# A change to a kernel

A Trainium2 kernel in raw Bass. Each change is traced through the code before it is run; then its result is given, and at the end why.

## The inputs

From the reference program:

~~~python
D_MODEL = 1024
BATCH = 1
SEQ = 512
DEPTH = 1
DEC_BATCH = 1
DEC_SEQ = 2048
PAST_LEN = 128
MIX_WIDTH = D_MODEL
FOURIER_WIDTH = D_MODEL // 2
N_FOURIER_GROUPS = 4
FOURIER_GROUP = FOURIER_WIDTH // N_FOURIER_GROUPS
HEAD_DIM = 64
N_HEADS = (MIX_WIDTH - FOURIER_WIDTH) // HEAD_DIM
N_KV_HEADS = 2
Q_PER_KV = N_HEADS // N_KV_HEADS
ATTN_WIDTH = N_HEADS * HEAD_DIM
KV_WIDTH = N_KV_HEADS * HEAD_DIM
IN_WIDTH = FOURIER_WIDTH + ATTN_WIDTH + 2 * KV_WIDTH
WINDOW = 128
BLOCK = 128
D_FF = 4 * D_MODEL
LN_EPS = 1e-5
DEEPNORM_ALPHA = (2.0 * DEPTH) ** 0.25
DEEPNORM_BETA = (8.0 * DEPTH) ** -0.25
NEG_BIG = -1e30
kernel_name = 'hymba_fnet_swa_alibi_deepnorm_encoder'
_drawn_inputs = setup_inputs
def setup_inputs(seed: int = 0) -> dict:
    key = jax.random.key(seed)
    ks = jax.random.split(key, 16)
    f32 = jnp.float32
    nrm = lambda k, shape, s: jax.random.normal(k, shape, f32) * s
    return {
        'x_prompt': nrm(ks[0], (BATCH, SEQ, D_MODEL), 1.0),
        'x_sample': nrm(ks[1], (DEC_BATCH, DEC_SEQ, D_MODEL), 1.0),
        'ln_emb_g': 1.0 + nrm(ks[2], (D_MODEL,), 0.02),
        'ln_emb_b': nrm(ks[3], (D_MODEL,), 0.02),
        'w_in': nrm(ks[4], (DEPTH, D_MODEL, IN_WIDTH), D_MODEL ** -0.5),
        'w_fourier': nrm(ks[5], (DEPTH, N_FOURIER_GROUPS, FOURIER_GROUP, FOURIER_GROUP), FOURIER_GROUP ** -0.5),
        'sink_logits': nrm(ks[6], (DEPTH, N_HEADS), 0.5),
        'w_out': nrm(ks[7], (DEPTH, MIX_WIDTH, D_MODEL), DEEPNORM_BETA * MIX_WIDTH ** -0.5),
        'ln_mix_g': 1.0 + nrm(ks[8], (DEPTH, D_MODEL), 0.02),
        'ln_mix_b': nrm(ks[9], (DEPTH, D_MODEL), 0.02),
        'w_ff1': nrm(ks[10], (DEPTH, D_MODEL, D_FF), D_MODEL ** -0.5),
        'w_ff2': nrm(ks[11], (DEPTH, D_FF, D_MODEL), DEEPNORM_BETA * D_FF ** -0.5),
        'ln_ffn_g': 1.0 + nrm(ks[12], (DEPTH, D_MODEL), 0.02),
        'ln_ffn_b': nrm(ks[13], (DEPTH, D_MODEL), 0.02),
    }
def setup_inputs(seed=0):
    import zlib
    import numpy as np
    out = dict(_drawn_inputs(seed))
    spreads = {}
    factors = {'ln_emb_b': 2.796,
     'sink_logits': 8.0,
     'ln_mix_g': 7.653,
     'ln_mix_b': 7.287,
     'ln_ffn_g': 8.284,
     'ln_ffn_b': 7.924}
    for name, (base, spread) in spreads.items():
        noise = np.random.default_rng([zlib.crc32(name.encode()), seed]).standard_normal(out[name].shape)
        drawn = base * np.exp(spread * noise) if base else spread * noise
        out[name] = __import__('jax').numpy.asarray(drawn.astype(out[name].dtype))
    for name, factor in factors.items():
        out[name] = (out[name] * factor).astype(out[name].dtype)
    return out
~~~

## The kernel

This version passes the check below. Parts that the changes do not touch are left out, as marked.

~~~python
import itertools
import math
from contextlib import ExitStack
import numpy as np
import concourse.bass as bass
from concourse import mybir
F32 = mybir.dt.float32
F32R = mybir.dt.float32r
ACT = mybir.ActivationFunctionType
ALU = mybir.AluOpType
P = 128
D = 1024
KT = D // P
SEQS = ((0, 512), (512, 2048))
TOK = sum(s for _, s in SEQS)
GRP = 512
NG = TOK // GRP
TPG = GRP // P
NT = TOK // P
FOUR = 512
NFG = 4
FOURIER_HALF = P // 2
HD = 64
NH = 8
# ... lines 25 to 29 left out
FROW = VROW + NKV * HD
UNITS = IN_W // P
# ... lines 32 to 34 left out
QSCALE = -1.0 / math.sqrt(HD)
# ... lines 36 to 49 left out
def split_mm(tensor, out, w_hi, w_lo, m_hi, m_lo, first, last, again=False):
# ... lines 51 to 56 left out
class Phase:
    def __init__(self, nc, ctx, phase, held):
        self.nc, self.ctx, self.phase, self.held, self.used = nc, ctx, phase, held, []
# ... lines 60 to 64 left out
    def sb(self, name, shape, dt=F32):
        return self.ctx.enter_context(self.nc.sbuf_tensor(f"{self.phase}_{name}", shape, dt))
    def ps(self, name, shape):
        return self.ctx.enter_context(self.nc.psum_tensor(f"{self.phase}_{name}", shape, F32))
    def sem(self, name):
        self.used.append(self.nc.alloc_semaphore(f"{self.phase}_{name}"))
        return self.used[-1]
# ... lines 72 to 78 stand in the diff
        al = Phase(nc, ctx, "a", held)
        x_nrm = place[:, 0:TPG * D].rearrange("p (j c) -> p j c", j=TPG)
        xg_own, gain, shift = (place[:, (TPG + i) * D:(TPG + i + 1) * D] for i in range(3))
        w_raw = place[:, (TPG + 3) * D:]
# ... lines 83 to 89 left out
        stage = al.sb("stage", [P, 4, GRP])
# ... lines 91 to 96 left out
        bank = al.ps("bank", [P, 8, 512])
# ... lines 98 to 105 left out
        x_ld, x_free = al.sems("x_ld", TPG), al.sem("x_free")
        stats_done, var_done, rstd_done = al.sem("stats_done"), al.sem("var_done"), al.sem("rstd_done")
        xn_ready = al.sem("xn_ready")
# ... lines 109 to 121 stand in the diff
            return len(range(s, UNITS, 4))
        block = al.block()
        @block.sync
        def _(sp):
# ... lines 126 to 146 left out
            def store_sums(g, j):
                sp.wait_ge(quad_done, 4 * g + j + 1)
                sp.sem_inc(passed, 1)
                sp.dma_start(t_d[bass.ds((4 * g + j) * P, P), :].rearrange("p (b c) -> p b c", b=4),
                             quad[:, j % 2, :, :]).then_inc(t_st[j % 2], 16)
# ... lines 152 to 155 left out
            def store_up(p):
                sp.wait_ge(quad_done, 4 * (NG - 1) + p + 1)
# ... lines 158 to 164 stand in the diff
                if more:
# ... lines 166 to 208 stand in the diff
                for j in range(TPG):
                    pool.wait_ge(x_free, (g - 1) * TPG + j + 1)
                    pool.dma_start(x_in[:, j, :], x[bass.ds(g * GRP + j * P, P), :]).then_inc(x_ld[j], 16)
# ... lines 212 to 231 left out
        def _(dve):
# ... lines 233 to 334 left out
            for i, (raw, hi, lo) in enumerate(first_tables):
# ... lines 336 to 338 left out
                dve.wait_ge(t_raw_ld[i], 16)
                dve.tensor_copy(hi, raw)
                dve.drain()
# ... lines 342 to 348 stand in the diff
                act.sem_inc(stage_st[s], 16)
            for j in range(TPG):
                act.sem_inc(xn_st[j], 16)
# ... lines 352 to 363 left out
            def body(g, first):
                early = 3 if first else KT
                if first:
                    for k in range(early):
                        w_high_rest(k)
                for k in range(KT):
                    act.wait_ge(turned, g * KT + KT + k + 1)
                    act.copy(xt_hi[:, k, :], bank[:, k, :]).then_inc(xt_hi_done, 1)
                if first:
                    for k in range(KT):
# ... lines 374 to 384 stand in the diff
                body(g, False)
        @block.tensor
        def _(pe):
            pe.sem_inc(turned, KT)
            pe.wait_ge(ident_in, 16)
            def body(g, first):
# ... lines 391 to 398 left out
                else:
                    pe.wait_ge(xn_ready, g * TPG + TPG)
                    for k in range(KT):
                        pe.wait_ge(stage_done, g * UNITS + (k + 9 if k < UNITS - 8 else k + 1))
                        for j in range(TPG):
# ... lines 404 to 419 stand in the diff
                                      xt_lo[:, k, :], k == 0, k == KT - 1)
                    mm.then_inc(proj_done, 1)
# ... lines 422 to 425 left out
    q, half = n // 4, n // 2
# ... lines 427 to 430 left out
    first, middle = (u[:, :, at] if len(u.shape) == 3 else u[:, at:at + 1] for at in (0, size // 2))
# ... lines 432 to 435 left out
def fold_short(dve, u_short, half_fold, ends, bias):
    size = SEQS[0][1]
    halves = half_fold.rearrange("p h (i s) -> p h i s", i=4)
    parts = ((slice(0, 2), ALU.subtract), (slice(2, 4), ALU.add))
    for tiles, op in parts:
        for h, (a, b, _) in enumerate(half_sums(u_short[:, tiles, :], size, op)):
            dve.tensor_tensor(halves[:, h, tiles, :], a, b, op)
    end_terms(dve, ends, bias, 0, u_short[:, 2:4, :], size)
    dve.drain()
    to = u_short.rearrange("p i t -> p (i t)")[:, 0:1024].rearrange("p (k i s) -> p k i s", k=2, i=4)
# ... lines 446 to 454 stand in the diff
    EVEN = COUNT * STEP
# ... lines 456 to 466 left out
    ENDS = {0: 0, 3: 2, 4: 3, 5: 4, 6: 5}
    with ExitStack() as ctx:
        al = Phase(nc, ctx, "b", held)
        chan, wf, in_ld = mixing
# ... lines 471 to 477 stand in the diff
        u_left = al.sb("u_left", [P, LONG + SHORT])
# ... lines 479 to 488 stand in the diff
        U_LD = {"sine0": 32, "sine1": 32, "left_short": 64, "left": 64, "cosine0": 16, "cosine1": 16}
        turned, z_hi_done, z_split = al.sem("turned"), al.sem("z_hi_done"), al.sem("z_split")
        mix_made, mix_done = al.sem("mix_made"), al.sem("mix_done")
# ... lines 492 to 500 stand in the diff
        def y_read(n, part):
            return ([(y_act, 2 * n + part + 1)] if n in BY_ACT else []) + (
# ... lines 503 to 506 left out
        def _(sp):
            tok0, size = SEQS[1]
            tok, tok_short = slice(tok0, tok0 + size), slice(SEQS[0][0], SEQS[0][0] + SHORT)
            def rows(at, count, cols):
                return proj_d[FROW + at:FROW + at + count, cols]
            def load_sines(i, u, loaded):
                for half in range(2):
                    sp.dma_start(u[half * HD:(half + 1) * HD, :], rows(FOUR // 2 + i * P + (1 - half) * HD, HD, tok)
                                 ).then_inc(loaded, 16)
            def load_left(cols, at, loaded):
                for g in range(NFG):
# ... lines 518 to 532 stand in the diff
            sp.wait_ge(short_act, NFG)
            sp.wait_ge(short_dve, NFG)
            sp.dma_start(heads_d[0:FOUR, tok_short].rearrange("(g c) t -> c g t", c=P),
                         out[0].rearrange("p (g t) -> p g t", t=SHORT)).then_inc(out_st[0], 16)
            for g in range(NFG):
# ... lines 538 to 549 stand in the diff
        @block.vector
        def _(dve):
            def fold(n):
                dve.wait_ge(u_ld[n], U_LD[units[n]])
                size = SHORT if is_short(n) else LONG
                q, u = size // 4, place[n][:, 0:size]
                cosine = not units[n].startswith("sine")
                dve.drain()
                for h, (a, b, op) in enumerate(half_sums(u, size, ALU.add if cosine else ALU.subtract)):
                    dve.tensor_tensor(half_fold[:, h, 0:q], a, b, op)
                if cosine:
                    end_terms(dve, ends, bias, ENDS[n], u, size)
                dve.drain()
                for kind in range(2):
                    dve.tensor_tensor(folds(n)[:, kind, :], half_fold[:, 0, 0:q], half_fold[:, 1, 0:q],
                                      ALU.add if cosine == (kind == 0) else ALU.subtract).then_inc(fold_done, 1)
            def table_low(i):
                hi, lo = tables[2 + i]
                dve.wait_ge(t_hi_done, i + 1)
                dve.tensor_tensor(lo, raw_tables[i], hi.bitcast(F32), ALU.subtract).then_inc(t_split, 1)
# ... lines 570 to 607 left out
            def mirrored_long(g):
# ... lines 609 to 615 stand in the diff
                                ).then_inc(long_dve, 1)
# ... lines 617 to 625 stand in the diff
            for n in range(2, N - 1):
                fold(n + 1)
# ... lines 628 to 635 left out
        def _(act):
# ... lines 637 to 639 left out
            def z_high(n):
                w = folds(n).shape[2]
                if n >= 2:
                    act.wait_ge(summed, 2 * (n - 1))
                for kind in range(2):
# ... lines 645 to 650 stand in the diff
# ... lines 651 to 693 left out
            def straight_long(g):
# ... lines 695 to 701 stand in the diff
                act.wait_ge(mixed_long, 2 * i + 2)
# ... lines 703 to 710 stand in the diff
            z_high(3)
# ... lines 712 to 722 left out
        def _(pe):
            def turn(n):
                if n:
# ... lines 726 to 733 stand in the diff
            def sums(n, part):
                if n > 1 or n and part:
                    for sem, count in y_read(n - 1, part):
# ... lines 737 to 801 left out
            for n in range(N):
# ... lines 803 to 808 left out
# ... lines 809 to 815 stand in the diff
    PT_BACK = (2, 2, 5, 3, 3, 3, 3, 3)
    with ExitStack() as ctx:
        al = Phase(nc, ctx, "c", held)
        k_raw, vt_raw, q_raw, snk, k_ld, v_ld, q_ld, snk_in = operands
        bias = al.sb("bias", [P, NH, 3 * P])
        ka = al.sb("ka", [P, NKV, TOK], F32R)
        kb = al.sb("kb", [P, NKV, TOK], F32R)
# ... lines 823 to 828 stand in the diff
        den = al.sb("den", [P, 2, NH])
        rden = al.sb("rden", [P, 2, NH])
# ... lines 831 to 837 stand in the diff
        pv = al.ps("pv", [P, 2, NH, HD])
# ... lines 839 to 844 left out
# ... lines 845 to 851 stand in the diff
        lasts = [(t + s) // P - 1 for t, s in SEQS]
# ... lines 853 to 880 left out
            def body(b, s, kbs, nxt):
                for h in range(NH):
                    before(b, s, h, nxt)
                    step(b, s, h, kbs, nxt)
# ... lines 885 to 889 left out
        passed, passed_pool, passed_dve = al.sem("passed"), al.sem("passed_pool"), al.sem("passed_dve")
        heads_v = heads_d[FOUR:, :].rearrange("(k p) t -> p k t", p=P)
        @block.sync
        def _(sp):
            sp.dma_start(bias[:], bias_d).then_inc(bias_in, 16)
            load_w_out(sp)
            def store(b, s, kbs, nxt):
                sp.wait_ge(ot_done, b + 1)
# ... lines 898 to 905 stand in the diff
                wait(pool, q_split, b - 1)
                load_queries(pool, b, s)
# ... lines 908 to 915 left out
            def body(b, s, kbs, nxt):
                if not isinstance(b, int) or b + 2 < NB:
                    load_q(b + 2, s)
# ... lines 919 to 924 stand in the diff
        def _(dve):
# ... lines 926 to 944 left out
            def denominators(b, s):
                dve.wait_ge(sink_exp, b + 1)
                dve.tensor_tensor(den[:, s, :], esum[:, s, :], esink[:, s, :], ALU.add)
                dve.drain()
                dve.reciprocal(rden[:, s, :], den[:, s, :])
# ... lines 950 to 955 stand in the diff
                                  ).then_inc(o_nrm_done, 1)
            def sink_minus_max(b, s):
                dve.drain()
# ... lines 959 to 1084 left out
    chan = np.zeros((P, NFG, 2, P))
    for g in range(NFG):
        c = np.array(fourier_channels(g))
        ends = c == 0
# ... lines 1089 to 1110 left out
def mix_rows(n):
# ... lines 1112 to 1119 stand in the diff
        yg = place2[:, 2 * D + 4 * P:4 * D + 4 * P].rearrange("p (s c) -> p s c", s=2)
        w_hi = al.sb("w_hi", [P, KT, D], F32R)
        w_lo = al.sb("w_lo", [P, KT, D], F32R)
        h_raw, xn, h_ld, xn_ld = first_tiles
        h_hi = al.sb("h_hi", [P, 2, KT, P], F32R)
# ... lines 1125 to 1131 stand in the diff
        mv = al.sb("mv", [P, 2, 2])
# ... lines 1133 to 1139 left out
        mix_done, y_done = al.sem("mix_done"), al.sem("y_done")
# ... lines 1141 to 1147 stand in the diff
        @block.sync
        def _(sp):
            sp.dma_start(gain, ln_g.partition_broadcast(P)).then_inc(const_in, 16)
            sp.dma_start(shift, ln_b.partition_broadcast(P)).then_inc(const_in, 16)
            for n in range(NT):
# ... lines 1153 to 1158 left out
                if n == 13:
                    load_w_first(sp)
            sp.wait_ge(mixed_done, NT // 2)
# ... lines 1162 to 1168 stand in the diff
                pool.wait_ge(h_split, n - 1)
                pool.dma_start(h_raw[:, n % 2, :, :], heads_v[:, :, mix_rows(n)]).then_inc(h_ld[n % 2], 16)
# ... lines 1171 to 1179 left out
                                   ).then_inc(rstd_done, 1)
# ... lines 1181 to 1186 stand in the diff
# ... lines 1187 to 1225 left out
        def _(dve):
# ... lines 1227 to 1230 left out
                                  ALU.subtract).then_inc(h_split, 1)
# ... lines 1232 to 1237 stand in the diff
                    add = dve.scalar_tensor_tensor(y[:, s, cols], xn[:, s, cols], ALPHA, mix[:, s, h, :],
# ... lines 1239 to 1282 left out
        def _(pe):
# ... lines 1284 to 1310 left out
            for n in range(2, NT):
                product(n)
# ... lines 1313 to 1319 stand in the diff
    BANK = {"P1": 0, "P2": 0, "P6": 1, "P7": 1, "P5": 2, "P3": 2, "P4": 3}
    with ExitStack() as ctx:
        al = Phase(nc, ctx, "u", held)
        x_hi = al.sb("x_hi", [P, NPROD, 4, 4, P], F32R)
        x_first, w_raw, x_first_ld, w_ld, (p1, u3, c22, h, h_sum) = first
        NFIRST = len(x_first_ld)
# ... lines 1326 to 1334 left out
        bank = al.ps("bank", [P, 2, 4, 512])
        x_ld = [*x_first_ld, *al.sems("x_ld", NPROD - NFIRST)]
# ... lines 1337 to 1347 left out
        passed = al.sem("passed")
        block = al.block()
        LAST = len(UP_GROUPS) - 1
# ... lines 1351 to 1381 left out
            def store_sums(g, n, p):
                size, col = UP_GROUPS[g][1], first_pair(g) * P
                sp.wait_ge(h_summed, n + 2)
                sp.sem_inc(passed, 1)
                sp.dma_start(h_d[3:7, bass.ds(p * P, P), col:col + size].rearrange("s p c -> p s c"),
                             h_sum[:, :, 0:size]).then_inc(h_sum_st, 16)
            def body(g, p, s, start, end):
                n = g * NP + p
                sp.wait_ge(wb_split, n + 1)
                sp.sem_inc(passed, 1)
                if (g or start) and not end:
                    load_w_sums(p + 1)
                elif end and g < LAST:
                    if g == 0:
                        sp.wait_ge(w_sum_st, 16 * (NP - 2))
                    load_w_sums(0)
                if not end:
                    if not (g == LAST and isinstance(p, int) and p == NP - 2):
                        load_w(n + 2, s, 0 if isinstance(p, int) and p == NP - 2 else p + 2)
                    else:
                        sp.wait_ge(h_st[11], 16 * (NP + 1))
                        load_down(sp, s)
                elif g < LAST:
                    load_w(n + 2, s, 1)
                else:
                    load_down(sp, s)
                if not start:
                    store_sums(g, n - 1, p - 1)
                elif g:
                    store_sums(g - 1, n - 1, NP - 1)
                for c in (11, 22, 21):
                    store_h(g, n, c, p)
                    if c == 11 and g == 0 and not start and not end:
                        store_w_sums(n + 1, p + 1)
            load_w_sums(0)
            pairs(sp, body)
        @block.gpsimd
# ... lines 1419 to 1424 stand in the diff
                    pool.dma_start(x_slot(x_lo, g, j), xb_d[q:first_pair(g + 1), :, j, :].rearrange("q p c -> p q c")
                                   ).then_inc(x_ld[j], 16)
# ... lines 1427 to 1523 left out
        def _(act):
# ... lines 1525 to 1591 left out
            for c in c_read:
                act.sem_inc(c_read[c], 1)
                if c != 12:
                    act.sem_inc(h_st[c], 16)
            act.sem_inc(h_summed, 1)
# ... lines 1597 to 1602 stand in the diff
            pairs(act, body)
# ... lines 1604 to 1661 left out
    LAST = len(UP_GROUPS) - 1
# ... lines 1663 to 1668 left out
        al = Phase(nc, ctx, "e", held)
# ... lines 1670 to 1685 left out
        bank = al.ps("bank", [P, 2, 4, 512])
        const_in, const_set = al.sem("const_in"), al.sem("const_set")
        h, h_sum, h_st, h_sum_st = last_pair
# ... lines 1689 to 1894 left out
def build(nc, d, s, y):
    held = []
    with ExitStack() as ctx:
        ident = ctx.enter_context(nc.sbuf_tensor("ac_ident", [P, P], F32))
        snk = ctx.enter_context(nc.sbuf_tensor("c_snk", [P, NH], F32))
        ctx.enter_context(nc.sbuf_tensor("pad", [P, 24], F32))
        vt_raw = ctx.enter_context(nc.sbuf_tensor("c_vt_raw", [P, TOK], F32))
        wf = vt_raw[:, 0:NFG * P].rearrange("p (g d) -> p g d", d=P)
        chan = vt_raw[:, NFG * P:3 * NFG * P].rearrange("p (g i r) -> p g i r", i=2, r=P)
        q_raw = ctx.enter_context(nc.sbuf_tensor("c_q_raw", [P, 2, NH, P], F32))
        k_raw = ctx.enter_context(nc.sbuf_tensor("c_k_raw", [P, NKV, TOK], F32))
        u_short = q_raw[:].rearrange("p s h t -> p (s h t)").rearrange("p (i t) -> p i t", t=SEQS[0][1])
        u_short_ld = nc.alloc_semaphore("b_u_short_ld")
        wide = [d[f"table{i}"].shape[1] for i in range(2)]
        keys_flat = k_raw[:].rearrange("p v t -> p (v t)")
        long_raw = [keys_flat[:, i * wide[1]:(i + 1) * wide[1]] for i in range(2)]
        table_raw = [keys_flat[:, 2 * wide[1]:2 * wide[1] + wide[0]], *long_raw, *long_raw]
        t_raw_ld = [nc.alloc_semaphore(f"b_t_raw_ld{i}") for i in range(5)]
        in_ld, snk_in, v_ld = (nc.alloc_semaphore(name) for name in ("b_in_ld", "c_snk_in", "c_v_ld"))
        k_ld = [nc.alloc_semaphore(f"c_k_ld{g}") for g in range(NG)]
# ... lines 1915 to 1918 left out
        def load_short_unit(sp):
            tok = slice(SEQS[0][0], SEQS[0][0] + SEQS[0][1])
            sines = s["proj"][FROW + FOUR // 2:FROW + FOUR, tok].rearrange("(i c) t -> c i t", c=P)
            for half in range(2):
                sp.dma_start(u_short[half * HD:(half + 1) * HD, 0:2, :], sines[(1 - half) * HD:(2 - half) * HD, :, :]
# ... lines 1924 to 1929 stand in the diff
        with ExitStack() as over:
            for i, width in enumerate((wide[0], wide[1], wide[1])):
                if i == 2:
                    at = 2 * (wide[0] + wide[1])
                    rest = over.enter_context(nc.sbuf_tensor("b_folding", [P, (TPG + 3) * D - at], F32))
                tile = over.enter_context(nc.sbuf_tensor(f"b_table{i}", [P, 2, width], F32R))
                split_tables.append((tile[:, 0, :], tile[:, 1, :]))
        half_fold = rest[:, 0:1024].rearrange("p (h s) -> p h s", h=2)
        ends, bias = (rest[:, 1024 + i * 12:1036 + i * 12].rearrange("p (e k) -> p e k", k=2) for i in range(2))
        parts = ctx.enter_context(ExitStack())
        place_ab = parts.enter_context(nc.sbuf_tensor("ab_place", [P, (TPG + 3) * D + 4 * IN_W], F32))
# ... lines 1941 to 1950 stand in the diff
                    tok = slice(g * GRP, (g + 1) * GRP)
# ... lines 1952 to 1956 left out
            def load_queries(pool, b, slot=None):
                slot = b if slot is None else slot
# ... lines 1959 to 1966 stand in the diff
            keys = k_raw[:].rearrange("p v t -> p (v t)")
            w_raw = [tile.rearrange("p (b c) -> p b c", b=4) for tile in (
# ... lines 1969 to 1972 left out
# ... lines 1973 to 1978 stand in the diff
                                 ).then_inc(w_ld[p], 16)
            def load_x_first(pool):
# ... lines 1981 to 1983 left out
            with ExitStack() as mixing:
# ... lines 1985 to 1994 left out
                def load_w_out(sp):
                    for k in range(KT):
# ... lines 1997 to 2005 stand in the diff
            raw_first = [tile.rearrange("p b c -> p (b c)")[:, half * D:(half + 1) * D] for tile in w_raw for half in range(2)]
# ... lines 2007 to 2013 stand in the diff
# ... lines 2014 to 2039 left out
~~~

## The check

Each version is built for the chip and then run in the instruction-level simulator with its race detector on. The run must end, and the outputs must be finite and agree with the reference within bounds. A version can fail by a data race, a semaphore race, a deadlock, NaN or inf, wrong values, a read of memory that it has not written, or a refusal by the build. The simulator fills memory that was never written with NaN and refuses most reads of bytes that still belong to an earlier tile.

## Change 1, to the kernel above

~~~diff
--- before.py
+++ after.py
@@ -72,7 +72,7 @@
     def sems(self, name, n):
         return [self.sem(f"{name}{i}") for i in range(n)]
 def embed_project(nc, held, x, ln_g, ln_b, w_in, ident, ident_d, xn_d, proj_d, w2_d, t_d, w1_d, ws_d, k_raw, place, load_mixing,
-                  load_short_unit, load_table, short_parts):
+                  load_short_unit, load_sine_unit, load_table, stage_st, short_parts):
     FC = 3 * P
     REST = IN_W - FC
     with ExitStack() as ctx:
@@ -109,13 +109,15 @@
         xn_st = al.sems("xn_st", TPG)
         turned, xt_hi_done, xt_done = al.sem("turned"), al.sem("xt_hi_done"), al.sem("xt_done")
         proj_done, stage_done = al.sem("proj_done"), al.sem("stage_done")
-        stage_st = al.sems("stage_st", 4)
         quad_ld, quad_done, t_st = al.sems("quad_ld", 2), al.sem("quad_done"), al.sems("t_st", 2)
         quad = w_raw[:, 0:2 * 4 * 512].rearrange("p (s b c) -> p s b c", s=2, b=4)
         passed = al.sem("passed")
-        first_tables, u_short, u_short_ld, t_raw_ld, (half_fold, ends, bias) = short_parts
-        tables_split = al.sem("tables_split")
+        first_tables, u_short, u_short_ld, u_sine, sine_folds, u_sine_ld, t_raw_ld, (half_fold, ends, bias) = short_parts
+        tables_split, short_folded = al.sem("tables_split"), al.sem("short_folded")
         PLAIN = FROW - FC
+        def order(first):
+            sines = FROW // P + 2
+            return list(range(UNITS)) if first else [sines, sines + 1, *range(FROW // P, sines), *range(FROW // P)]
         def folded(k):
             return xg[k // 2 % 2][:, k % 2 * FOUR:(k % 2 + 1) * FOUR]
         def uses(s):
@@ -158,7 +160,7 @@
                 to = ws_d[p * P:(p + 1) * P, :].rearrange("p (l h c) -> p l h c", l=2, h=2)
                 for h in range(2):
                     sp.dma_start(to[:, :, 1 - h, :], quad[:, p, 2 * h:2 * h + 2, :]).then_inc(t_st[p], 16)
-            def body(g, more):
+            def body(g, more, first=False):
                 for j in range(TPG):
                     sp.wait_ge(xn_ready, g * TPG + j + 1)
                     sp.dma_start(xn_d[bass.ds(g * GRP + j * P, P), :], x_nrm[:, j, :]).then_inc(xn_st[j], 16)
@@ -166,43 +168,46 @@
                     load_quad(g, 0)
                     load_quad(g, 1)
                 else:
+                    for slot in range(4):
+                        sp.wait_ge(stage_st[slot], uses(slot) * 16 + 16)
+                    load_short_unit(sp)
                     for i in range(3):
                         load_table(sp, i)
                     load_up(0)
                     load_up(1)
-                for m in (1, 0, *range(2, UNITS)):
-                    if m:
-                        sp.wait_ge(stage_done, g * UNITS + UNITS + m + 1)
-                    sp.dma_start(proj_d[m * P:(m + 1) * P, bass.ds(g * GRP, GRP)], stage[:, m % 4, :]
-                                 ).then_inc(stage_st[m % 4], 16)
-                    if not more and m == 2:
-                        for slot in range(4):
-                            sp.wait_ge(stage_st[slot], uses(slot) * 16 + 16)
-                        load_short_unit(sp)
-                    if not more and m in (6, UNITS - 1):
-                        i = 3 if m == 6 else 4
-                        sp.wait_ge(tables_split, i - 1)
-                        load_table(sp, i)
-                    if more and m in (5, UNITS - 1):
-                        for j in (0, 1) if m == 5 else (2, 3):
-                            store_sums(g, j)
-                    if not more and m == 5:
+                rows = order(first)
+                for i in (1, 0, *range(2, UNITS)):
+                    m = rows[i]
+                    if i:
+                        sp.wait_ge(stage_done, g * UNITS + UNITS + i + 1)
+                    sp.dma_start(proj_d[m * P:(m + 1) * P, bass.ds(g * GRP, GRP)], stage[:, i % 4, :]
+                                 ).then_inc(stage_st[i % 4], 16)
+                    if not more and i == 3:
                         store_up(0)
                         store_up(1)
-                    if more and m == 5:
+                    if not more and i in (4, 7):
+                        sp.wait_ge(tables_split, i // 4 + 1)
+                        load_table(sp, i // 4 + 2)
+                    if not more and i == 5:
+                        sp.wait_ge(stage_st[0], 16 * (uses(0) * (NG - 1) + 2))
+                        sp.wait_ge(short_folded, 1)
+                        load_sine_unit(sp)
+                    if more and i in (5, UNITS - 1):
+                        for j in (0, 1) if i == 5 else (2, 3):
+                            store_sums(g, j)
+                    if more and i == 5:
                         load_quad(g, 2)
                         load_quad(g, 3)
             sp.wait_ge(w_split, 2 * KT)
             sp.wait_ge(w_folded, KT)
-            with sp.Fori(0, NG - 1) as g:
+            body(0, True, True)
+            with sp.Fori(1, NG - 1) as g:
                 body(g, True)
             body(NG - 1, False)
             for s in range(2):
                 sp.wait_ge(t_st[s], 16 * (2 * (NG - 1) + 3))
             for j in range(TPG):
                 sp.wait_ge(xn_st[j], 16 * (NG + 1))
-            for s in range(4):
-                sp.wait_ge(stage_st[s], 16 * (uses(s) * NG + 1))
         @block.gpsimd
         def _(pool):
             def load_x(g):
@@ -342,7 +347,9 @@
                 dve.tensor_tensor(lo, raw, hi.bitcast(F32), ALU.subtract).then_inc(tables_split, 1)
                 if i == 1:
                     dve.wait_ge(u_short_ld, 48)
-                    fold_short(dve, u_short, half_fold, ends, bias)
+                    fold_short(dve, u_short, half_fold, ends, bias).then_inc(short_folded, 1)
+            dve.wait_ge(u_sine_ld, 64)
+            fold_sine(dve, u_sine, half_fold, sine_folds)
         @block.scalar
         def _(act):
             for s in range(4):
@@ -374,11 +381,11 @@
                         w_high_four(k)
                         if k + early < KT:
                             w_high_rest(k + early)
-                for m in range(UNITS):
-                    act.wait_ge(proj_done, g * UNITS + m + 1)
-                    act.wait_ge(stage_st[m % 4], g * (16 * uses(m % 4)) + (m // 4) * 16 + 16)
+                for i, m in enumerate(order(first)):
+                    act.wait_ge(proj_done, g * UNITS + i + 1)
+                    act.wait_ge(stage_st[i % 4], g * (16 * uses(i % 4)) + (i // 4) * 16 + 16)
                     is_q = m < KROW // P
-                    act.mul(stage[:, m % 4, :], bank[:, m % 8, :], QSCALE if is_q else 1.0
+                    act.mul(stage[:, i % 4, :], bank[:, i % 8, :], QSCALE if is_q else 1.0
                             ).then_inc(stage_done, 1)
             body(0, True)
             with act.Fori(1, NG) as g:
@@ -404,16 +411,16 @@
                             mm = pe.transpose(bank[:, k, j * P:(j + 1) * P], x_nrm[:, j, k * P:(k + 1) * P],
                                               ident[:])
                         mm.then_inc(turned, 1)
-                for m in range(UNITS):
-                    out = bank[:, m % 8, :]
-                    if m >= 8:
-                        pe.wait_ge(stage_done, g * UNITS + UNITS + m - 7)
+                for i, m in enumerate(order(first)):
+                    out = bank[:, i % 8, :]
+                    if i >= 8:
+                        pe.wait_ge(stage_done, g * UNITS + UNITS + i - 7)
                     for k in range(KT):
                         if first and m in (0, FC // P):
                             pe.wait_ge(w_split, (KT if m else 0) + k + 1)
                         if first and m == FROW // P:
                             pe.wait_ge(w_four_split, k + 1)
-                        if m == 0:
+                        if i == 0:
                             pe.wait_ge(xt_done, g * KT + k + 1)
                         cols = slice(m * P, (m + 1) * P)
                         mm = split_mm(pe, out, w_hi[:, k, cols], w_lo[:, k, cols], xt_hi[:, k, :],
@@ -446,9 +453,19 @@
     for kind in range(2):
         for tiles, op in parts:
             op = op if kind == 0 else {ALU.add: ALU.subtract, ALU.subtract: ALU.add}[op]
-            dve.tensor_tensor(to[:, kind, tiles, :], halves[:, 0, tiles, :], halves[:, 1, tiles, :], op)
-def fourier(nc, held, proj_d, mixing, ident, u_short, short_table, tables, raw_tables, t_ld, folding, heads_d, load_keys_values,
-            load_queries):
+            last = dve.tensor_tensor(to[:, kind, tiles, :], halves[:, 0, tiles, :], halves[:, 1, tiles, :], op)
+    return last
+def fold_sine(dve, u, half_fold, to):
+    q = SEQS[1][1] // 4
+    low, high = u
+    dve.drain()
+    dve.tensor_tensor(half_fold[:, 0, :], low[:, 1:q + 1], high[:, 2 * q - 1:q - 1:-1], ALU.subtract)
+    dve.tensor_tensor(half_fold[:, 1, :], low[:, 2 * q - 1:q - 1:-1], high[:, 1:q + 1], ALU.subtract)
+    dve.drain()
+    for kind in range(2):
+        dve.tensor_tensor(to[:, kind, :], half_fold[:, 0, :], half_fold[:, 1, :], ALU.add if kind else ALU.subtract)
+def fourier(nc, held, proj_d, mixing, ident, u_short, sine_folds, short_table, tables, raw_tables, t_ld, folding, heads_d, stage_st,
+            out_st, load_keys_values, load_queries):
     SHORT, LONG = (size for _, size in SEQS)
     ODD, HALF = 512, LONG // 8
     COUNT, WIDE, STEP = even_columns(LONG)
@@ -471,7 +488,6 @@
         half_fold, ends, bias = folding
         t_last = al.sb("t_last", [P, 2, 2, W], F32R)
         tables = [*tables, *((t_last[:, i, 0, :], t_last[:, i, 1, :]) for i in range(2))]
-        heads_more = [al.sb(f"heads{i}", [P, LONG]) for i in range(2)]
         z_hi = al.sb("z_hi", [P, 2, 2, 512], F32R)
         z_lo = al.sb("z_lo", [P, 2, 2, 512], F32R)
         u_a, u_b = al.sb("u_a", [P, LONG]), al.sb("u_b", [P, LONG])
@@ -479,10 +495,11 @@
         y_short = al.sb("y_short", [P, NFG, EVEN0 + ODD0])
         y_long = al.sb("y_long", [P, NFG, EVEN + ODD])
         mix = al.sb("mix", [P, NFG, 2, P])
+        heads_more = [al.sb(f"heads{i}", [P, LONG]) for i in range(2)]
         bank = al.ps("bank", [P, 8, 512])
         u_cos0, u_flat = u_short, u_short.rearrange("p i t -> p (i t)")
-        place = [u_flat, u_a[:], u_b[:], u_left[:, LONG:], u_left[:, 0:LONG], u_flat, u_a[:]]
-        out = [heads_more[0][:], heads_more[1][:], u_b[:], u_left[:, 0:LONG], heads_more[0][:]]
+        place = [u_flat, None, u_b[:], u_left[:, LONG:], u_left[:, 0:LONG], u_flat, u_a[:]]
+        out = [heads_more[0][:], u_b[:], u_left[:, 0:LONG], heads_more[0][:], heads_more[1][:]]
         t_hi_done, t_split = al.sem("t_hi_done"), al.sem("t_split")
         left_zero, fold_done = al.sem("left_zero"), al.sem("fold_done")
         u_ld = [None, *al.sems("u_ld", N - 1)]
@@ -492,9 +509,12 @@
         summed, y_act, y_dve, y_zero = al.sem("summed"), al.sem("y_act"), al.sem("y_dve"), al.sem("y_zero")
         mixed_short, short_act, short_dve = al.sem("mixed_short"), al.sem("short_act"), al.sem("short_dve")
         mixed_long, long_act, long_dve = al.sem("mixed_long"), al.sem("long_act"), al.sem("long_dve")
-        out_st = al.sems("out_st", 5)
         block = al.block()
+        def stores(slot):
+            return 16 * (len(range(slot, UNITS, 4)) * NG + 1)
         def folds(n):
+            if n == 1:
+                return sine_folds
             return place[n][:, 0:2 * (ODD0 if units[n] == "left_short" else 512)].rearrange("p (k s) -> p k s", k=2)
         def is_short(n):
             return units[n] in ("short", "left_short")
@@ -518,15 +538,17 @@
                     slot = 0 if g < 2 else 32
                     sp.dma_start(u_left[LEFT_ROW[g]:LEFT_ROW[g] + 1, at:at + cols.stop - cols.start],
                                  rows(FOUR // 2 + g * HD + slot, 1, cols)).then_inc(loaded, 16)
-            load_sines(0, u_a, u_ld[1])
+            for slot in range(4):
+                sp.wait_ge(stage_st[slot], stores(slot) - 32)
             load_sines(1, u_b, u_ld[2])
             sp.wait_ge(left_zero, 1)
             load_left(tok_short, LONG, u_ld[3])
             load_left(tok, 0, u_ld[4])
-            sp.wait_ge(turned, 2 * 0 + 2)
+            sp.dma_start(u_a[:], rows(P, P, tok)).then_inc(u_ld[6], 16)
+            sp.wait_ge(turned, 2 * 1 + 2)
             sp.dma_start(u_flat, rows(0, P, tok)).then_inc(u_ld[5], 16)
-            sp.wait_ge(turned, 2 * 1 + 2)
-            sp.dma_start(u_a[:], rows(P, P, tok)).then_inc(u_ld[6], 16)
+            for slot in range(4):
+                sp.wait_ge(stage_st[slot], stores(slot))
             sp.wait_ge(mix_made, 2)
             sp.wait_ge(t_split, 2)
             load_keys_values(sp)
@@ -538,12 +560,14 @@
                 sp.wait_ge(long_act, 2 * g + 2)
                 sp.wait_ge(long_dve, 2 * g + 2)
                 sp.dma_start(heads_d[g * P:(g + 1) * P, tok], out[1 + g]).then_inc(out_st[1 + g], 16)
-            for slot in range(5):
+            for slot in range(4):
                 sp.wait_ge(out_st[slot], 16)
         @block.gpsimd
         def _(pool):
             pool.memset(u_left[:], 0.0).then_inc(left_zero, 1)
             pool.memset(y_short[:, :, WIDE0:EVEN0], 0.0).then_inc(y_zero, 1)
+            for slot in range(4):
+                pool.wait_ge(stage_st[slot], stores(slot))
             pool.wait_ge(turned, 2 * 5 + 2)
             for b in range(2):
                 load_queries(pool, b)
@@ -609,7 +633,7 @@
                 i, to = 2 * g + 1, out[1 + g]
                 b = mix_bank(i)
                 dve.wait_ge(mixed_long, 2 * i + 1)
-                if g == 3:
+                if g == 2:
                     dve.wait_ge(out_st[0], 16)
                 dve.tensor_copy(to[:, LONG - 2:LONG - 2 * WIDE:-2], bank[:, b, 1:WIDE])
                 dve.tensor_copy(to[:, LONG - 2 * WIDE:LONG // 2:-2], bank[:, b + 1, 0:LONG // 4 - WIDE]
@@ -617,9 +641,8 @@
                 dve.wait_ge(mixed_long, 2 * i + 2)
                 dve.tensor_copy(to[:, LONG - 1:LONG // 2:-2], bank[:, b + 2, 0:ODD]).then_inc(long_dve, 1)
             z_low(0)
-            fold(1)
+            table_low(0)
             z_low(1)
-            table_low(0)
             table_low(1)
             take_cosines_short()
             fold(2)
@@ -645,6 +668,8 @@
                     act.wait_ge(turned, 2 * n + kind + 1)
                     act.copy(z_hi[:, n % 2, kind, 0:w], bank[:, kind, 0:w]).then_inc(z_hi_done, 1)
             def copy_mix():
+                for slot in range(4):
+                    act.wait_ge(stage_st[slot], stores(slot))
                 for i in range(2):
                     act.wait_ge(mix_made, i + 1)
                     act.copy(mix[:, 2 * i:2 * i + 2, :, :].rearrange("p g m d -> p (g m d)"), bank[:, 5 + i, :]
@@ -695,7 +720,7 @@
                 i, to = 2 * g, out[1 + g]
                 b = mix_bank(i)
                 act.wait_ge(mixed_long, 2 * i + 1)
-                if g == 3:
+                if g == 2:
                     act.wait_ge(out_st[0], 16)
                 act.copy(to[:, 0:2 * WIDE - 1:2], bank[:, b, 0:WIDE])
                 act.copy(to[:, 2 * WIDE:LONG // 2 + 1:2], bank[:, b + 1, 0:LONG // 4 + 1 - WIDE]).then_inc(long_act, 1)
@@ -703,8 +728,8 @@
                 act.copy(to[:, 1:LONG // 2:2], bank[:, b + 2, 0:ODD]).then_inc(long_act, 1)
             z_high(0)
             table_high(0)
+            z_high(1)
             table_high(1)
-            z_high(1)
             take_sines_short()
             z_high(2)
             take_sines(1)
@@ -726,8 +751,8 @@
                     pe.wait_ge(z_split, 2 * n)
                 count = folds(n).shape[2] // P
                 for kind in range(2):
-                    if n:
-                        pe.wait_ge(fold_done, 2 * (n - 1) + kind + 1)
+                    if n > 1:
+                        pe.wait_ge(fold_done, 2 * (n - 2) + kind + 1)
                     for i in range(count):
                         mm = pe.transpose(bank[:, kind, i * P:(i + 1) * P], folds(n)[:, kind, i * P:(i + 1) * P], ident[:])
                     mm.then_inc(turned, 1)
@@ -809,7 +834,7 @@
                 if n == 5:
                     mix_short()
             mix_long()
-def attend(nc, held, bias_d, ident, operands, load_queries, heads_d, load_w_out, load_first_heads):
+def attend(nc, held, bias_d, ident, operands, load_queries, heads_d, fourier_st, ot_st, load_w_out, load_first_heads):
     AHEAD = {"scores": 6, "bias": 5, "exp": 4, "turn": 3, "high": 2, "rest": 1, "values": 0}
     NB = NT
     PT_BANK = (0, 1, 2, 0, 1, 2, 0, 1)
@@ -823,6 +848,7 @@
         v_rows = al.sb("v_rows", [P, NB, NKV, HD])
         qs = al.sb("qs", [P, 2, NH, P], F32R)
         prob = al.sb("prob", [P, 4, 3 * P])
+        neg_sink = al.sb("neg_sink", [P, NH])
         nmax = al.sb("nmax", [P, 2, NH])
         esink = al.sb("esink", [P, 2, NH])
         esum = al.sb("esum", [P, 2, NH])
@@ -831,7 +857,6 @@
         p_t = al.sb("p_t", [P, 4, 3 * P])
         o_nrm = al.sb("o_nrm", [P, 2, NH, HD])
         ot = al.sb("ot", [P, 2, 4, P])
-        neg_sink = al.sb("neg_sink", [P, NH])
         sc = al.ps("sc", [P, 2, 512])
         pt = al.ps("pt", [P, 3, 512])
         tr = al.ps("tr", [P, 4, P])
@@ -845,7 +870,7 @@
         pt_done, p_t_done = al.sem("pt_done"), al.sem("p_t_done")
         pv_done, sink_arg, sink_exp = al.sem("pv_done"), al.sem("sink_arg"), al.sem("sink_exp")
         o_nrm_done = al.sem("o_nrm_done")
-        tr_done, ot_done, ot_st = al.sem("tr_done"), al.sem("ot_done"), al.sems("ot_st", 2)
+        tr_done, ot_done = al.sem("tr_done"), al.sem("ot_done")
         block = al.block()
         FIRST, MID, LAST = (1, 2), (0, 1, 2), (0, 1)
         firsts = [t // P for t, _ in SEQS]
@@ -898,8 +923,6 @@
                 sp.sem_inc(passed, 1)
                 sp.dma_start(heads_v[:, :, bass.ds(b * P, P)], ot[:, s, :, :]).then_inc(ot_st[s], 16)
             blocks(sp, store)
-            for s in range(2):
-                sp.wait_ge(ot_st[s], 16 * (NB // 2))
         @block.gpsimd
         def _(pool):
             def load_q(b, s):
@@ -919,6 +942,7 @@
                 if not isinstance(b, int) or b + 2 < NB:
                     round_q(b + 2, s)
             blocks(pool, body)
+            pool.wait_ge(fourier_st, 16)
             pool.wait_ge(ot_st[0], 16 * 3)
             load_first_heads(pool)
         @block.vector
@@ -950,6 +974,8 @@
                 dve.drain()
             def normalise(b, s):
                 wait(dve, tr_done, b - 1)
+                if isinstance(b, int) and b == 0:
+                    dve.wait_ge(fourier_st, 16)
                 dve.wait_ge(pv_done, b * NH + NH)
                 dve.tensor_tensor(o_nrm[:, s, :, :], pv[:, s, :, :],
                                   rden[:, s, :].unsqueeze(2).to_broadcast([P, NH, HD]), ALU.mult
@@ -1112,8 +1138,8 @@
     g, q, half = pair_of(n // 2)[0], pair_of(n // 2)[1], n % 2
     tok0 = UP_GROUPS[g][0] + half * UP_GROUPS[g][1] + q * P
     return slice(tok0, tok0 + P)
-def mix_out(nc, held, xn_d, heads_d, ln_g, ln_b, ident, place, place2, w_ld, x1_d, xb_d, first_tiles, load_x_first,
-            load_w_first):
+def mix_out(nc, held, xn_d, heads_d, ln_g, ln_b, ident, place, place2, w_ld, x1_d, xb_d, first_tiles, ot_st, mixed_st,
+            load_x_first, load_w_first):
     with ExitStack() as ctx:
         al = Phase(nc, ctx, "d", held)
         gain, shift, b12 = place2[:, 0:D], place2[:, D:2 * D], place2[:, 2 * D:2 * D + 4 * P]
@@ -1125,7 +1151,7 @@
         h_lo = al.sb("h_lo", [P, 2, KT, P], F32R)
         y = al.sb("y", [P, 2, D])
         x1 = al.sb("x1", [P, 2, D])
-        mixed = place[:, 0:2 * 7 * 4 * P].rearrange("p (s j c) -> p s j c", s=2, j=7)
+        mixed = place[:, KT * D - 2 * 7 * 4 * P:].rearrange("p (s j c) -> p s j c", s=2, j=7)
         eps = al.sb("eps", [P, 1])
         mhalf = al.sb("mhalf", [P, 1])
         stats = al.sb("stats", [P, 2, 2, 6])
@@ -1141,7 +1167,6 @@
         stats_done, var_done, rstd_done = al.sem("stats_done"), al.sem("var_done"), al.sem("rstd_done")
         x1_done, x1_st = al.sem("x1_done"), al.sems("x1_st", 2)
         turned, quarters_done, mixed_done = al.sem("turned"), al.sem("quarters_done"), al.sem("mixed_done")
-        mixed_st = al.sems("mixed_st", 2)
         heads_v = heads_d.rearrange("(k p) t -> p k t", p=P)
         w_raw = [place[:, k * D:(k + 1) * D] for k in range(KT)]
         block = al.block()
@@ -1162,7 +1187,7 @@
             sp.dma_start(xb_d[NT // 2 - 1], mixed[:, (NT // 2 - 1) % 2, :, :]).then_inc(mixed_st[(NT // 2 - 1) % 2], 16)
             for s in range(2):
                 sp.wait_ge(x1_st[s], 16 * (NT // 2))
-                sp.wait_ge(mixed_st[s], 16 * (NT // 4))
+            sp.wait_ge(mixed_st[0], 16 * (NT // 4))
         @block.gpsimd
         def _(pool):
             def load_heads(n):
@@ -1181,6 +1206,8 @@
             pool.memset(eps[:], EPS).then_inc(const_set, 1)
             pool.memset(mhalf[:], -0.5).then_inc(const_set, 1)
             pool.wait_ge(const_set, 2)
+            for s in range(2):
+                pool.wait_ge(ot_st[s], 16 * (NT // 2))
             for n in range(NT):
                 if n + 2 < NT:
                     load_heads(n + 2)
@@ -1232,6 +1259,9 @@
             def norm(n):
                 s = n % 2
                 dve.wait_ge(mix_done, n + 1)
+                if n == 0:
+                    for slot in range(2):
+                        dve.wait_ge(ot_st[slot], 16 * (NT // 2))
                 dve.wait_ge(xn_ld[s], 16 * (n // 2 + 1))
                 for h in range(2):
                     cols = slice(h * 512, (h + 1) * 512)
@@ -1313,7 +1343,7 @@
                 transpose(n - 2)
             transpose(NT - 2)
             transpose(NT - 1)
-def mlp_up(nc, held, xb_d, w1_d, ws_d, h_d, first, h_st, h_sum_st, load_down):
+def mlp_up(nc, held, xb_d, w1_d, ws_d, h_d, first, xb_st, h_st, h_sum_st, load_down):
     NP = FF // (2 * P)
     NPROD = len(UP_ORDER)
     W_SLOT = {"A11": (0, 0), "A12": (0, 1), "S1": (0, 2), "S2": (0, 3), "A22": (1, 0), "S3": (1, 1), "S4": (1, 2)}
@@ -1419,6 +1449,8 @@
         def _(pool):
             for g in range(len(UP_GROUPS)):
                 q = first_pair(g)
+                if g == LAST:
+                    pool.wait_ge(xb_st, 16 * (NT // 4))
                 for j in range(0 if g else NFIRST, NPROD):
                     if g:
                         pool.wait_ge(prod_done, (g * NP - 1) * NPROD + j + 1)
@@ -1597,6 +1629,7 @@
             act.sem_inc(h_sum_st, 16)
             x_high(0, 1)
             wa_high_sum(0, 0, 0)
+            act.wait_ge(xb_st, 16 * (NT // 4))
             x_high(0, 2)
             wb_high(0, 0)
             x_high(0, 3)
@@ -1924,6 +1957,18 @@
                              ).then_inc(u_short_ld, 16)
             sp.dma_start(u_short[:, 2:4, :], s["proj"][FROW:FROW + FOUR // 2, tok].rearrange("(i c) t -> c i t", c=P)
                          ).then_inc(u_short_ld, 16)
+        u_sine_ld = nc.alloc_semaphore("b_u_sine_ld")
+        stage_st = [nc.alloc_semaphore(f"a_stage_st{slot}") for slot in range(4)]
+        queries_flat = q_raw[:].rearrange("p s h t -> p (s h t)")
+        u_sine = (queries_flat[:, 1024:2048], vt_raw[:, TOK - 1024:TOK])
+        sine_folds = queries_flat[:, 1024:2048].rearrange("p (k s) -> p k s", k=2)
+        def load_sine_unit(sp):
+            for half in range(2):
+                for part in range(2):
+                    tok = SEQS[1][0] + part * 1024
+                    sp.dma_start(u_sine[part][half * HD:(half + 1) * HD, :],
+                                 s["proj"][FROW + FOUR // 2 + (1 - half) * HD:FROW + FOUR // 2 + (2 - half) * HD, tok:tok + 1024]
+                                 ).then_inc(u_sine_ld, 16)
         def load_table(sp, i):
             sp.dma_start(table_raw[i], d["table1"][(i - 1) * P:i * P, :] if i else d["table0"]).then_inc(t_raw_ld[i], 16)
         split_tables = []
@@ -1941,10 +1986,11 @@
         folding = (half_fold, ends, bias)
         first_tables = [(raw, *split) for raw, split in zip(table_raw, split_tables)]
         embed_project(nc, held, d["x"], d["ln_emb_g"], d["ln_emb_b"], d["w_in"], ident, d["ident"], s["x_norm"], s["proj"],
-                      d["w_ff2"], s["t"], d["w_ff1"], s["ws"], k_raw, place_ab, load_mixing, load_short_unit, load_table,
-                      (first_tables, u_short, u_short_ld, t_raw_ld, folding))
+                      d["w_ff2"], s["t"], d["w_ff1"], s["ws"], k_raw, place_ab, load_mixing, load_short_unit, load_sine_unit, load_table,
+                      stage_st, (first_tables, u_short, u_short_ld, u_sine, sine_folds, u_sine_ld, t_raw_ld, folding))
         with ExitStack() as stages:
             q_ld = [nc.alloc_semaphore(f"c_q_ld{slot}") for slot in range(2)]
+            out_st = [nc.alloc_semaphore(f"b_out_st{i}") for i in range(5)]
             q_view = s["proj"][0:KROW, :].rearrange("(h d) t -> d h t", d=HD)
             def load_keys_values(sp):
                 for g in range(NG):
@@ -1959,8 +2005,8 @@
                 for half in range(2):
                     pool.dma_start(q_raw[half * HD:(half + 1) * HD, slot, :, :], q_view[:, :, bass.ds(b * P, P)]
                                    ).then_inc(q_ld[slot], 16)
-            fourier(nc, held, s["proj"], (chan, wf, in_ld), ident, u_short, split_tables[0], split_tables[1:], long_raw,
-                    t_raw_ld[3:], folding, s["heads"], load_keys_values, load_queries)
+            fourier(nc, held, s["proj"], (chan, wf, in_ld), ident, u_short, sine_folds, split_tables[0], split_tables[1:], long_raw,
+                    t_raw_ld[3:], folding, s["heads"], stage_st, out_st, load_keys_values, load_queries)
             parts.close()
             x_more = stages.enter_context(nc.sbuf_tensor("u_x_first", [P, 3, 4 * 512], F32))
             x_first = [x_more[:, j, :] for j in range(3)]
@@ -1973,6 +2019,8 @@
             x_ld = [nc.alloc_semaphore(f"u_x_first_ld{j}") for j in range(3)]
             w_ld = [nc.alloc_semaphore(f"u_w_ld{slot}") for slot in range(2)]
             w_out_ld = [nc.alloc_semaphore(f"d_w_ld{k}") for k in range(KT)]
+            ot_st = [nc.alloc_semaphore(f"c_ot_st{slot}") for slot in range(2)]
+            mixed_st = [nc.alloc_semaphore(f"d_mixed_st{slot}") for slot in range(2)]
             def load_w_first(sp):
                 for p in range(2):
                     sp.dma_start(w_raw[p], d["w_ff1"][p * P:(p + 1) * P, :].rearrange("p (b c) -> p b c", b=4)
@@ -1997,9 +2045,9 @@
                         sp.dma_start(place[:, k * D:(k + 1) * D], d["w_out"][k * P:(k + 1) * P, :]
                                      ).then_inc(w_out_ld[k], 16)
                 attend(nc, held, d["bias"], ident, (k_raw, vt_raw, q_raw, snk, k_ld, v_ld, q_ld, snk_in), load_queries,
-                       s["heads"], load_w_out, load_first_heads)
+                       s["heads"], out_st[4], ot_st, load_w_out, load_first_heads)
                 mix_out(nc, held, s["x_norm"], s["heads"], d["ln_mix_g"], d["ln_mix_b"], ident, place, keys, w_out_ld,
-                        s["x1"], s["xb"], (h_raw, xn, h_ld, xn_ld), load_x_first, load_w_first)
+                        s["x1"], s["xb"], (h_raw, xn, h_ld, xn_ld), ot_st, mixed_st, load_x_first, load_w_first)
             h_st = {c: nc.alloc_semaphore(f"u_h{c}_st") for c in (11, 21, 22)}
             h_sum_st = nc.alloc_semaphore("u_h_sum_st")
             op_ld = [nc.alloc_semaphore(f"e_op_ld{slot}") for slot in range(8)]
@@ -2007,7 +2055,7 @@
             def load_down(sp, slot):
                 for n in (2 * slot, 2 * slot + 1):
                     load_step(sp, (0, 0, n), raw_first[n], op_ld[n], s["h"], d["w_ff2"], s["t"])
-            mlp_up(nc, held, s["xb"], d["w_ff1"], s["ws"], s["h"], (x_first, w_raw, x_ld, w_ld, small), h_st, h_sum_st,
+            mlp_up(nc, held, s["xb"], d["w_ff1"], s["ws"], s["h"], (x_first, w_raw, x_ld, w_ld, small), mixed_st[1], h_st, h_sum_st,
                    load_down)
         mlp_down(nc, held, s["x1"], s["h"], d["w_ff2"], s["t"], d["ln_ffn_g"], d["ln_ffn_b"], y, raw_first, op_ld,
                  (*small[3:], h_st, h_sum_st))
~~~

### Trace

1. Hunks in the diff's order:
   - `embed_project` takes `stage_st`, `load_sine_unit`, `u_sine`, `sine_folds`, `u_sine_ld`. It adds `short_folded` and `order`.
   - The sync body of phase a loads the short unit earlier, walks `rows[i]`, moves the table loads to `i in (4, 7)`, adds the sine load at `i == 5`, and drops the closing `stage_st` waits.
   - Vector folds the long sine unit. Scalar and tensor loops use `order(first)`.
   - `fourier` drops unit 1's load and fold, permutes `out`, shifts `fold_done` counts, and waits on `stores(slot)`.
   - `attend`, `mix_out` and `mlp_up` receive `fourier_st`, `ot_st`, `mixed_st`, `xb_st`. End-of-phase store waits move into the consumers, and `mixed` moves to the end of `place`.
   - `build` allocates the shared semaphores and views.

2. Unit order. IN_W is 512 + 512 + 256 = 1280, so UNITS = 10. The Fourier part is 512 wide and `FROW = VROW + NKV * HD` puts it last, so FROW = 768 and FROW // P = 6, with `sines` = 8. Later groups run [8, 9, 6, 7, 0, 1, 2, 3, 4, 5]. Banks go by `i % 8`, and at i = 8 `pe.wait_ge(stage_done, g * UNITS + UNITS + i - 7)` covers the copy that emptied bank 0. Group 0 keeps natural order, so its weight waits at m = 0, 3, 6 still precede the uses. Stage slots go by `i % 4` in both Scalar and sync. The renaming is consistent.

3. Does the early short load see group 0's rows? `sp.wait_ge(stage_st[slot], uses(slot) * 16 + 16)` gives 64, 64, 48, 48: the initial 16 plus all of group 0's stores. Stores on one slot are serialised by Scalar's wait before it refills that slot. The rows are there.

4. Does the sine load see unit 8 for tokens 512 to 2559? Unit 8 is i = 0 on slot 0 for g = 1 to 4. `16 * (uses(0) * (NG - 1) + 2)` is 16 * 14: the initial one, twelve from groups 0 to 3, and group 4's i = 0. The destination `queries_flat[:, 1024:2048]` holds short tiles 2 and 3, last read before the drain inside `fold_short`. `short_folded` comes from its final instruction. The other half, `vt_raw[:, 1536:2560]`, starts where `chan` ends (3 * 4 * 128 = 1536). Four DMAs make 64, which Vector waits for.

5. Fold arithmetic: q = 512. `low[:, 1:513]` pairs with `high[:, 1023:511:-1]`, and `low[:, 1023:511:-1]` with `high[:, 1:513]`, 512 elements each. The signs are subtract for kind 0 and add for kind 1, as the printed `fold` gives a sine. Outputs overwrite `low` only after `dve.drain()`. This agrees.

6. Table loads in the last group: which tables does `i in (4, 7)` fetch?
   - At i = 4: `i // 4 + 1` is 2 and `i // 4 + 2` is 3. Sync waits for `tables_split` 2 and issues `load_table(sp, 3)`.
   - At i = 7: 7 // 4 is also 1. Sync again waits for `tables_split` 2 and again issues `load_table(sp, 3)`.
   - Before the change, `i = 3 if m == 6 else 4` with `tables_split, i - 1` issued table 3 and then table 4.
   
   Table 3 is therefore loaded twice and table 4 never. No other printed caller reaches index 4: the only remaining loop is `for i in range(3)`.

7. Are the two loads of table 3 ordered? Both write `table_raw[3]`, which is `long_raw[0]`, with `.then_inc(t_raw_ld[i], 16)`. Between them sync stores units, waits on `stage_st[0]` and `short_folded`, and loads the sine unit. `short_folded` belongs to the short unit's fold after table 1's split and does not depend on the load issued at i = 4. None of the printed waits between them is on `t_raw_ld[3]`, and the `tables_split` wait repeats a value already met. The Trainium skill's DMA page says that two DMAs on the same engine and queue have no write ordering; only the full completion semaphore orders them. The two writes of the same SBUF bytes are unordered. The values are identical, but the accesses still race, and both are issued on every schedule.

8. What follows in phase b? `t_ld` is `t_raw_ld[3:]`. The body of `table_high` is left out; its wait for table index 0 would be on `t_raw_ld[3]`, which now receives 32 in two lots, so a wait for 16 could be met while the other DMA still writes the bytes that `table_low(0)` reads. For index 1 the semaphore `t_raw_ld[4]` receives nothing. A wait on it would never end, and without one `long_raw[1]` would hold table 2. The hang comes after the duplicate DMA and after `table_high(0)`.

9. Phase b loads: `stores(slot) - 32` is 224 for slots 0 and 1, covering i = 0 and 1 of group 4, units 8 and 9. For slots 2 and 3 it is 144, only through group 3. Does the `u_a` load of unit 7 (i = 3, slot 3) then run early? Scalar waited for 4 * 32 + 16 + 16 = 160 on slot 3 before staging i = 7, and sync waited for that `stage_done`, so unit 7's store had landed. The load is ordered.

10. Fourier counts: unit 2 is the first fold in phase b, and `pe.wait_ge(fold_done, 2 * (n - 2) + kind + 1)` gives 1 and 2 for n = 2. The u_flat reload waits for `turned` 4, after unit 1's transposes read `sine_folds`. `heads_more[0]` is reused as out[3], and both engines wait for `out_st[0]` at g == 2. These agree.

11. Later phases: `fourier_st` is `out_st[4]`, waited by Vector before the first `o_nrm` write and by the pool before the first heads load. Both `ot_st` slots are awaited at 16 * 10 by the pool in `mix_out`. `mixed_st[1]` is awaited at 80 = 16 * (NT // 4) before `x_high(0, 2)` and the last group's load. Whether earlier x reads avoid that store depends on lines left out.

12. Weighing: the duplicate load of table 3 is certain and comes first, in phase a, as two unordered DMA writes to `long_raw[0]`. The missing table 4 would leave phase b waiting forever, if the detector accepted the duplicate and the reads of table index 0 behind it. The shared `t_raw_ld[3]` count is a lesser candidate. The forecast is a failure, most likely reported as a data race, with a hang the main alternative.

Verdict before the run: it fails with a data race (chance of passing: 3 in 100).

### Result

The version failed with a data race.

~~~text
RaceCondition: Single-core race (core 0)
WRITE(c_k_raw) without proper synchronization with prior op WRITE(c_k_raw) that updates b_t_raw_ld3 to 16, but this WRITE only waited on b_t_raw_ld3 >= 0. Both are SDMA packets (numbered per (queue, engine) ring, over the whole run, in the order their producers registered them): prior is packets on HWDGE queue of SP (qSPDynamicHW) engines 0,1,2,3,4,5,6,7,8,9,10,11,12,13,14,15 (#135 on engine 0); current is packets on HWDGE queue of SP (qSPDynamicHW) engines 0,1,2,3,4,5,6,7,8,9,10,11,12,13,14,15 (#143 on engine 0): same ring (engine 0), but no packet from #135 up to (not including) #143 carries [cut]
Prior Instruction I-364 :  SP DMACopy wait:S[a_tables_split]>=2 out=[dt.float32@c_k_raw_set:[[5120, 128], [1, 2112]]] in=[dt.float32@table1_set+540672:[[2112, 128], [1, 2112]]] queue=qSPDynamicHW mode=Copy oob_is_err=True cce_op=AluOpType.bypass single_packet=False ant_dge_precooked=True  update:S[b_t_raw_ld3]+=16
Current Instruction I-378 :  SP DMACopy wait:S[a_tables_split]>=2 out=[dt.float32@c_k_raw_set:[[5120, 128], [1, 2112]]] in=[dt.float32@table1_set+540672:[[2112, 128], [1, 2112]]] queue=qSPDynamicHW mode=Copy oob_is_err=True cce_op=AluOpType.bypass single_packet=False ant_dge_precooked=True  update:S[b_t_raw_ld3]+=16
~~~

## Trying a fix

Steps 6 and 7 found it: I-364 and I-378, both waiting for `a_tables_split` 2, copy one block of `table1` into `c_k_raw` and raise `b_t_raw_ld3`; the packet text is cut. The second index must yield 3 and 4 from the divisions, which 8 does and `7` does not.

~~~diff
--- before.py
+++ after.py
@@ -186,5 +186,5 @@
                         store_up(0)
                         store_up(1)
-                    if not more and i in (4, 7):
+                    if not more and i in (4, 8):
                         sp.wait_ge(tables_split, i // 4 + 1)
                         load_table(sp, i // 4 + 2)
~~~

At i = 8 sync waits for `tables_split` 3 and issues `load_table(sp, 4)`, so `long_raw[1]` is overwritten only after table 2 is split, and each late semaphore receives one 16. Vector's split of table 2 needs nothing that sync issues after this wait, and staging the last unit needs from sync only the store of i = 5, issued by then, so no cycle appears. The remaining risk is a second fault in the moved waits of the later phases, whose SBUF overlaps rest on lines left out. Chance of passing: 86 in 100.

The patched version passed the check.

The run confirms that loading tables 3 and 4 once each, at i = 4 and i = 8, passes the check; the patched version was not run on a chip. The patch cures the fault. Table 4's load is issued at i = 8, one position after the change's second late load, which fetched table 3 again. Naming indices 3 and 4 explicitly at i = 4 and 7, with waits for `tables_split` 2 and 3, would be another mend. No run tested a hunk of the change alone.

## Why change 1 failed

The deciding rule is on the DMA page of the Trainium skill: sharing a queue or engine does not order two writes; only the full completion count does. Before the change, `i = 3 if m == 6 else 4` named each late table once, so each had its own buffer and semaphore.

A chip would be harmed too (not run): index 4 is never loaded, so phase b either hangs or `table_low(1)` reads table 2.

The trace in hindsight. The forecast was right, by the true cause. Steps 6 and 7 decided it, and both hold.

Step 5's pairing rests on `half_sums`, whose body is left out, and step 8's waits on `table_high`, also left out; step 11 leaves the x reads open. The result settles that the duplicate load is met before any hang. The hang or stale table of step 8 was not run; the patched version lacks that fault, since it loads index 4 at i = 8. Its pass in the simulator also leaves no race found in the reordered stores and moved waits of steps 2 to 4 and 9 to 11.

To carry over. When an edit replaces an explicit choice of load index by arithmetic on a loop position, evaluate it at every position that reaches it, and check that every intended load is issued as often as before. A buffer may be loaded again after the earlier load's full completion count and the last read of what it brought.
